# A change to a kernel

A Trainium2 kernel in Tile for eight cores. Each change is traced through the code before it is run; then its result is given, and at the end why.

## The inputs

From the reference program:

~~~python
D_MODEL = 1024
BATCH = 1
SEQ = 2048
DEPTH = 1
ATTN_HEADS = 8
HEAD_DIM = 64
ATTN_WIDTH = ATTN_HEADS * HEAD_DIM
GMLP_GROUPS = 4
GMLP_GROUP_DIM = 128
GMLP_WIDTH = GMLP_GROUPS * GMLP_GROUP_DIM
MIX_WIDTH = ATTN_WIDTH + GMLP_WIDTH
IN_WIDTH = 3 * ATTN_WIDTH + 2 * GMLP_WIDTH
CHUNK = 128
WINDOW_DILATIONS = ((128, 1), (512, 4), (2048, 16))
BLOCK = 128
D_FF = 4 * D_MODEL
EPS = 1e-6
kernel_name = "hybrid_dilated_attn_gmlp_block"
_first_inputs = setup_float32
_narrow_inputs = setup_float32
_drawn_inputs = setup_float32
def setup_float32(seed: int = 0) -> dict:
    key = jax.random.key(0)
    ks = jax.random.split(key, 16)
    f32 = jnp.float32
    def nrm(k, shape, scale):
        return jax.random.normal(k, shape, f32) * scale
    L = DEPTH
    return {
        "x": jax.random.normal(ks[0], (BATCH, SEQ, D_MODEL), f32),
        "norm1_g": 1.0 + nrm(ks[1], (L, D_MODEL), 0.02),
        "w_in": nrm(ks[2], (L, D_MODEL, IN_WIDTH), D_MODEL ** -0.5),
        "q_norm_g": 1.0 + nrm(ks[3], (L, HEAD_DIM), 0.02),
        "k_norm_g": 1.0 + nrm(ks[4], (L, HEAD_DIM), 0.02),
        "ln_v_g": 1.0 + nrm(ks[5], (L, GMLP_GROUPS, GMLP_GROUP_DIM), 0.02),
        "ln_v_b": nrm(ks[6], (L, GMLP_GROUPS, GMLP_GROUP_DIM), 0.02),
        "w_spatial": nrm(ks[7], (L, GMLP_GROUPS, CHUNK, CHUNK), CHUNK ** -0.5),
        "b_spatial": 1.0 + nrm(ks[8], (L, GMLP_GROUPS, CHUNK), 0.1),
        "attn_out_g": 1.0 + nrm(ks[9], (L, ATTN_WIDTH), 0.02),
        "gmlp_out_g": 1.0 + nrm(ks[10], (L, GMLP_WIDTH), 0.02),
        "w_out": nrm(ks[11], (L, MIX_WIDTH, D_MODEL), MIX_WIDTH ** -0.5),
        "norm2_g": 1.0 + nrm(ks[12], (L, D_MODEL), 0.02),
        "w_ff1": nrm(ks[13], (L, D_MODEL, D_FF), D_MODEL ** -0.5),
        "w_ff2": nrm(ks[14], (L, D_FF, D_MODEL), D_FF ** -0.5),
    }
def setup_float32(seed=0):
    import zlib
    import numpy as np
    out = dict(_first_inputs(seed))
    spreads = {}
    factors = {'q_norm_g': 4.551,
     'k_norm_g': 5.818,
     'ln_v_g': 8.0,
     'ln_v_b': 8.0,
     'attn_out_g': 5.419,
     'gmlp_out_g': 5.092,
     'norm2_g': 3.817}
    for name, (base, spread) in spreads.items():
        noise = np.random.default_rng([zlib.crc32(name.encode()), seed]).standard_normal(out[name].shape)
        drawn = base * np.exp(spread * noise) if base else spread * noise
        out[name] = __import__('jax').numpy.asarray(drawn.astype(out[name].dtype))
    for name, factor in factors.items():
        out[name] = (out[name] * factor).astype(out[name].dtype)
    return out
def setup_float32(seed=0):
    out = dict(_narrow_inputs(seed))
    wider = {'ln_v_g': 4.29, 'ln_v_b': 4.1, 'b_spatial': 3.53, 'attn_out_g': 3.97, 'gmlp_out_g': 3.99}
    for name, times in wider.items():
        mean = out[name].mean()
        out[name] = (mean + times * (out[name] - mean)).astype(out[name].dtype)
    return out
def setup_float32(seed=0):
    import zlib
    import numpy as np
    out = dict(_drawn_inputs(seed))
    spreads = {}
    factors = {}
    for name, (base, spread) in spreads.items():
        noise = np.random.default_rng([zlib.crc32(name.encode()), seed]).standard_normal(out[name].shape)
        drawn = base * np.exp(spread * noise) if base else spread * noise
        out[name] = __import__('jax').numpy.asarray(drawn.astype(out[name].dtype))
    for name, factor in factors.items():
        out[name] = (out[name] * factor).astype(out[name].dtype)
    return out
def setup_inputs():
    return {k: jnp.asarray(v).astype(jnp.bfloat16) for k, v in setup_float32(0).items()}
~~~

## The kernel

This version passes the check below.

~~~python
import numpy as np
import ml_dtypes
import concourse.bass as bass
from concourse import mybir
BF = mybir.dt.bfloat16
FH = mybir.dt.float16
F32 = mybir.dt.float32
ACT = mybir.ActivationFunctionType
ALU = mybir.AluOpType
E = mybir.EngineType
AX = mybir.AxisListType.X
EPS = 1e-6
LNEXP = "natural_log_exp_and_others"
NEG = -1e30
GROUPS = [list(range(8))]
def input_shard_spec():
    return {"x": (None, ("core_a", "core_b", "hbm"), None)}
def _mask_tables():
    p = np.arange(128)
    r, i = p // 32, p % 32
    t = 4 * i + r
    m = np.zeros((128, 2, 416), np.float32)
    kk = np.arange(160)
    d4 = (kk[None] >= i[:, None]) & (kk[None] <= i[:, None] + 128)
    k = np.arange(128)
    prev = k[None] >= t[:, None]
    diag = k[None] <= t[:, None]
    full = np.concatenate([d4, prev, diag], axis=1)
    m[:, 0] = np.where(full, 0.0, NEG)
    first = np.concatenate([d4, np.zeros_like(prev), diag], axis=1)
    m[:, 1] = np.where(first, 0.0, NEG)
    d16 = np.where(np.arange(32)[None] <= i[:, None], 0.0, NEG)
    q = np.arange(128)
    tri = np.concatenate([q[:, None] <= q[None], q[:, None] >= q[None]], axis=1)
    return m.reshape(128, 832), d16, np.where(tri, 0.0, NEG)
def _aug_tables():
    tok = np.arange(2048)
    c = (tok // 4) % 4
    onehot = (c[None] == np.arange(4)[:, None]).astype(np.float32)
    qp = (onehot * 32768.0).reshape(4, 16, 32, 4).transpose(0, 1, 3, 2).reshape(4, 2048)
    ka = np.where(onehot > 0, 0.0, -32768.0)
    return np.stack([qp, ka], axis=1)
def kernel(tc, ins, outs):
    nc = tc.nc
    out = outs[0]
    masks, mask16, tri = _mask_tables()
    aug = _aug_tables()
    pack = np.concatenate([np.eye(128), tri, mask16, masks], axis=1).astype(ml_dtypes.bfloat16)
    d_pack = nc.inline_tensor(pack, name="c_pack")
    d_identh = nc.inline_tensor(np.eye(128, dtype=np.float16), name="c_identh")
    d_aug = nc.inline_tensor(aug.astype(np.float16), name="c_aug")
    with (
        tc.sbuf_pool(name="w", bufs=1) as wp,
        tc.sbuf_pool(name="work", bufs=2) as kp,
        tc.psum_pool(name="ps", bufs=1) as ps,
        tc.manual_schedule(engines={E.PE, E.Activation, E.DVE, E.Pool, E.SP}),
    ):
        x = [wp.tile([128, 1024], BF, name=f"x{b}") for b in range(2)]
        for b in range(2):
            nc.sync.dma_start(x[b][:], ins["x"][0, 128 * b : 128 * b + 128, :])
        cst = wp.tile([128, 1248], BF, name="cst")
        identh = wp.tile([128, 128], FH, name="identh")
        rows = wp.tile([30, 128], BF, name="rows")
        nc.scalar.dma_start(cst[:], d_pack[:])
        nc.scalar.dma_start(identh[:], d_identh[:])
        ident, mT, mk16, mk = cst[:, 0:128], cst[:, 128:384], cst[:, 384:416], cst[:, 416:1248]
        nc.scalar.preload_act_table_set(LNEXP)
        w_in = ins["w_in"][0].rearrange("(c p) n -> p c n", p=128)
        win = {}
        for i in (0, 1, 2, 4, 3):
            win[i] = wp.tile([128, 8, 512], BF, name=f"win{i}", tag="w8", bufs=12)
            for h in range(2):
                nc.sync.dma_start(win[i][:, 4 * h : 4 * h + 4, :], w_in[:, 4 * h : 4 * h + 4, 512 * i : 512 * i + 512])
        eps = wp.tile([128, 1], F32, name="eps")
        nc.vector.memset(eps[:], EPS)
        ones = wp.tile([128, 1], BF, name="ones")
        nc.vector.memset(ones[:], 1.0)
        for name, at, n in (
            ("norm1_g", 0, 8), ("norm2_g", 8, 8), ("attn_out_g", 16, 4), ("gmlp_out_g", 20, 4),
        ):
            nc.gpsimd.dma_start(rows[at : at + n, :], ins[name][0].rearrange("(c p) -> c p", p=128))
        nc.gpsimd.dma_start(rows[24:28, :], ins["b_spatial"][0])
        for name, at in (("q_norm_g", 28), ("k_norm_g", 29)):
            nc.gpsimd.dma_start(
                rows[at : at + 1, :].rearrange("a (h d) -> a h d", h=2),
                ins[name][:, :].unsqueeze(1).to_broadcast([1, 2, 64]),
            )
        qT = wp.tile([128, 2048], FH, name="qT")
        qP = wp.tile([128, 2048], FH, name="qP")
        kT = wp.tile([128, 2048], FH, name="kT")
        kA = wp.tile([128, 2048], FH, name="kA")
        nc.gpsimd.memset(qP[64:128, :], 0.0)
        nc.gpsimd.memset(kA[64:128, :], 0.0)
        nc.gpsimd.dma_start(qP[64:68, :], d_aug[:, 0])
        nc.gpsimd.dma_start(kA[64:68, :], d_aug[:, 1])
        wsp = wp.tile([128, 4, 128], BF, name="wsp")
        nc.gpsimd.dma_start(wsp[:], ins["w_spatial"][0].rearrange("g t s -> t g s"))
        lng = wp.tile([128, 512], BF, name="lng")
        lnb = wp.tile([128, 512], BF, name="lnb")
        nc.gpsimd.dma_start(lng[:], ins["ln_v_g"][0].rearrange("g c -> (g c)").unsqueeze(0).to_broadcast([128, 512]))
        nc.gpsimd.dma_start(lnb[:], ins["ln_v_b"][0].rearrange("g c -> (g c)").unsqueeze(0).to_broadcast([128, 512]))
        nc.gpsimd.memset(qT[64:128, :], 0.0)
        nc.gpsimd.memset(kT[64:128, :], 0.0)
        nc.gpsimd.memset(kT[96:97, :], 64.0)
        V = wp.tile([128, 48, 128], BF, name="V")
        nc.gpsimd.affine_select(
            out=wsp[:], in_=wsp[:], pattern=[[0, 4], [-1, 128]], base=0, channel_multiplier=1,
            compare_op=ALU.is_ge, fill=0.0,
        )
        nc.gpsimd.memset(V[:, :, 64:128], 1.0)
        def rstd(dst, src, scale):
            nc.scalar.activation(dst, src, ACT.Ln, bias=eps[:], scale=scale)
            nc.scalar.activation(dst, dst, ACT.Exp, scale=-0.5)
        turn = [0]
        def pst(shape, dt, name):
            turn[0] += 1
            tag = ("t", "t", "p", "o")[turn[0] % 4]
            return ps.tile(shape, dt, name=name, tag=tag, bufs=2 if tag == "t" else 1)
        sends = [wp.tile([64, 8, 256], FH if i < 2 else BF, name=f"send{i}", tag="b4", bufs=7) for i in range(3)]
        hT = wp.tile([128, 8, 256], FH, name="hT", tag="b4", bufs=7)
        vT = wp.tile([64, 2048], BF, name="vT", tag="b4", bufs=7)
        s1 = [wp.tile([128, 1], F32, name=f"s1_{b}") for b in range(2)]
        hs = []
        for b in range(2):
            junk = kp.tile([128, 1024], BF, name="junk", bufs=1)
            nc.scalar.activation(junk[:], x[b][:], ACT.Square, accum_out=s1[b][:])
            rstd(s1[b][:], s1[b][:], 1.0 / 1024)
            h = kp.tile([128, 1024], FH, name="h")
            nc.vector.tensor_scalar(h[:], x[b][:], s1[b][:], None, op0=ALU.mult)
            hs.append(h)
        vec = wp.tile([128, 30], F32, name="vec")
        gq = wp.tile([128, 2], F32, name="gq")
        for b in range(2):
            for half in range(2):
                pt = pst([128, 4, 128], FH, "pt")
                for c in range(4):
                    cc = 4 * half + c
                    nc.tensor.transpose(pt[:, c, :], hs[b][:, 128 * cc : 128 * cc + 128], identh[:])
                if b == 0 and half == 0:
                    pv = ps.tile([128, 32], BF, name="pv", tag="big", bufs=2)
                    nc.tensor.transpose(pv[:, 0:30], rows[:], ident[0:30, 0:30])
                    nc.vector.tensor_copy(vec[:], pv[:, 0:30])
                    nc.vector.tensor_scalar(gq[:, 0:1], vec[:, 28:29], 0.125, None, op0=ALU.mult)
                    nc.vector.tensor_copy(gq[:, 1:2], vec[:, 29:30])
                for c in range(4):
                    cc = 4 * half + c
                    dst = hT[:, cc, 128 * b : 128 * b + 128]
                    if half:
                        nc.vector.tensor_scalar(dst, pt[:, c, :], vec[:, cc : cc + 1], None, op0=ALU.mult)
                    else:
                        nc.scalar.activation(dst, pt[:, c, :], ACT.Copy, scale=vec[:, cc : cc + 1])
        def project(i):
            pj = ps.tile([128, 2, 512], F32, name="big", bufs=2)
            for b in range(2):
                for c in range(8):
                    nc.tensor.matmul(
                        pj[:, b, :], lhsT=hT[:, c, 128 * b : 128 * b + 128], rhs=win[i][:, c, :],
                        start=c == 0, stop=c == 7,
                    )
            return pj
        def evacuate(i, pj):
            nats = []
            for b in range(2):
                nat = kp.tile([128, 512], FH if i < 2 else BF, name=f"nat{i}", tag="nat", bufs=4)
                if i < 2:
                    sq = kp.tile([128, 512], F32, name="sq", bufs=1)
                    nc.scalar.activation(sq[:], pj[:, b, :], ACT.Square)
                    ss = kp.tile([128, 8], F32, name="ss")
                    nc.vector.tensor_reduce(out=ss[:], in_=sq[:].rearrange("p (h d) -> p h d", h=8), op=ALU.add, axis=AX)
                    rstd(ss[:], ss[:], 1.0 / 64)
                    nc.vector.tensor_tensor(
                        out=nat[:].rearrange("p (h d) -> p h d", h=8),
                        in0=pj[:, b, :].rearrange("p (h d) -> p h d", h=8),
                        in1=ss[:].unsqueeze(2).to_broadcast([128, 8, 64]), op=ALU.mult,
                    )
                elif b == 0:
                    nc.scalar.activation(nat[:], pj[:, b, :], ACT.Copy)
                else:
                    nc.vector.tensor_copy(nat[:], pj[:, b, :])
                nats.append(nat)
            return nats
        def flip(i, nats):
            for b in range(2):
                pt = pst([128, 4, 128], FH if i < 2 else BF, "pt")
                for j in range(4):
                    nc.tensor.transpose(pt[:, j, :], nats[b][:, 128 * j : 128 * j + 128], identh[:] if i < 2 else ident)
                for e in range(2):
                    src = pt[64 * e : 64 * e + 64, :, :]
                    dst = sends[i][:, e::2, 128 * b : 128 * b + 128]
                    if i < 2:
                        sc = gq[64 * e : 64 * e + 64, i : i + 1]
                        if b == 0:
                            nc.vector.tensor_scalar(dst, src, sc, None, op0=ALU.mult)
                        else:
                            nc.scalar.activation(dst, src, ACT.Copy, scale=sc)
                    elif b == 0:
                        nc.vector.tensor_copy(dst, src)
                    else:
                        nc.scalar.copy(dst, src)
        recvs = [qT[0:64, :], kT[0:64, :], vT[:, :]]
        with tc.collective(replica_groups=GROUPS, shared_outs=[qT[:], kT[:], vT[:]], sems=3) as cc:
            incs = []
            def send(i):
                dst = recvs[i].rearrange("p (r f) -> p r f", r=8)
                incs.append(cc.remote_dma_broadcast_einops(
                    dst, sends[i][:], remote_sem=cc.sems[i], rearrange="R P S F -> S P R F",
                ))
            nq = evacuate(0, project(0))
            nk = evacuate(1, project(1))
            flip(0, nq)
            send(0)
            nv = evacuate(2, project(2))
            flip(1, nk)
            send(1)
            pg = project(4)
            flip(2, nv)
            send(2)
            pw = pst([128, 4, 128], BF, "pw")
            for g in range(4):
                nc.tensor.transpose(pw[:, g, :], wsp[:, g, :], ident)
            wsT = wp.tile([128, 4, 128], BF, name="wsT")
            nc.vector.tensor_copy(wsT[:], pw[:])
            pu = project(3)
            gg = wp.tile([128, 2, 512], F32, name="gg", tag="b4", bufs=7)
            uu = wp.tile([128, 2, 512], BF, name="uu")
            for b in range(2):
                nc.scalar.activation(gg[:, b, :], pg[:, b, :], ACT.Gelu_apprx_tanh)
            for b in range(2):
                nc.scalar.activation(uu[:, b, :], pu[:, b, :], ACT.Gelu_apprx_tanh)
            nc.scalar.preload_act_table_set(LNEXP)
            for i in range(3):
                cc.wait_inc(cc.sems[i], incs[i], acquire=[recvs[i]])
        wo = [wp.tile([128, 4, 1024], BF, name=f"wout{i}", tag="w8", bufs=12) for i in range(2)]
        nc.gpsimd.tensor_copy(wo[1][0:1, 0, 0:1], vT[0:1, 0:1])
        w_out = ins["w_out"][0].rearrange("(c p) n -> p c n", p=128)
        for h in (2, 3, 0, 1):
            nc.sync.dma_start(wo[h // 2][:, 2 * (h % 2) : 2 * (h % 2) + 2, :], w_out[:, 2 * h : 2 * h + 2, :])
        w1 = []
        w_ff1 = ins["w_ff1"][0].rearrange("(c p) n -> p c n", p=128)
        def load_w1(i, after=None):
            w1.append(wp.tile([128, 8, 512], BF, name=f"w1_{i}", tag="w8", bufs=12))
            if after is not None:
                nc.gpsimd.tensor_copy(w1[i][0:1, 0, 0:1], after)
            for h in range(2):
                nc.sync.dma_start(w1[i][:, 4 * h : 4 * h + 4, :], w_ff1[:, 4 * h : 4 * h + 4, 512 * i : 512 * i + 512])
        for i in range(5):
            load_w1(i)
        mF = wp.tile([128, 4, 256], BF, name="mF")
        for b in range(2):
            st = kp.tile([128, 4, 6], F32, name="st")
            mv = kp.tile([128, 4, 2], F32, name="mv")
            for g in range(4):
                nc.vector.bn_stats(st[:, g, :], gg[:, b, 128 * g : 128 * g + 128])
            for g in range(4):
                nc.vector.bn_aggr(mv[:, g, :], st[:, g, :])
            rs = kp.tile([128, 4], F32, name="rs")
            rstd(rs[:], mv[:, :, 1], 1.0)
            gn = kp.tile([128, 512], BF, name="gn")
            for g in range(4):
                nc.vector.tensor_scalar(
                    gn[:, 128 * g : 128 * g + 128], gg[:, b, 128 * g : 128 * g + 128],
                    mv[:, g, 0:1], rs[:, g : g + 1], op0=ALU.subtract, op1=ALU.mult,
                )
            nc.vector.tensor_tensor(out=gn[:], in0=gn[:], in1=lng[:], op=ALU.mult)
            nc.vector.tensor_tensor(out=gn[:], in0=gn[:], in1=lnb[:], op=ALU.add)
            pz = pst([128, 4, 128], F32, "pz")
            for g in range(4):
                nc.tensor.matmul(pz[:, g, :], lhsT=wsT[:, g, :], rhs=gn[:, 128 * g : 128 * g + 128], start=True, stop=True)
            m = kp.tile([128, 512], BF, name="m")
            for g in range(4):
                nc.vector.scalar_tensor_tensor(
                    out=m[:, 128 * g : 128 * g + 128], in0=pz[:, g, :], scalar=vec[:, 24 + g : 25 + g],
                    in1=uu[:, b, 128 * g : 128 * g + 128], op0=ALU.add, op1=ALU.mult,
                )
            junk = kp.tile([128, 1024], BF, name="junk", bufs=1)
            sm = kp.tile([128, 1], F32, name="sm")
            nc.scalar.activation(junk[:, 0:512], m[:], ACT.Square, accum_out=sm[:])
            rstd(sm[:], sm[:], 1.0 / 512)
            nc.vector.tensor_scalar(m[:], m[:], sm[:], None, op0=ALU.mult)
            pt = pst([128, 4, 128], BF, "pt")
            for g in range(4):
                nc.tensor.transpose(pt[:, g, :], m[:, 128 * g : 128 * g + 128], ident)
            nc.vector.tensor_copy(mF[:, :, 128 * b : 128 * b + 128], pt[:])
        def copy_chunk(s):
            nc.gpsimd.tensor_copy(kA[0:64, 512 * s : 512 * s + 512], kT[0:64, 512 * s : 512 * s + 512])
            nc.vector.tensor_copy(
                qP[0:64, 512 * s : 512 * s + 512].rearrange("p (b r i) -> p b r i", r=4, i=32),
                qT[0:64, 512 * s : 512 * s + 512].rearrange("p (b i r) -> p b r i", r=4, i=32),
            )
        def v_kind(kind):
            pvv = pst([128, 16, 64], BF, "pvv")
            for n in range(16):
                if kind == 0:
                    src = vT[:, 128 * n : 128 * n + 128]
                elif kind == 1:
                    r, s = n // 4, n % 4
                    src = vT[:, 512 * s + r : 512 * s + r + 509 : 4]
                else:
                    src = vT[:, n : n + 2033 : 16]
                nc.tensor.transpose(pvv[:, n, :], src, ident[0:64, 0:64])
            nc.scalar.copy(V[:, 16 * kind : 16 * kind + 16, 0:64], pvv[:])
        aT = wp.tile([64, 2048], BF, name="aT", tag="b4", bufs=7)
        negM = wp.tile([128, 16], BF, name="negM")
        perm = ident.rearrange("p (r i) -> p i r", r=4)
        def scores(b):
            S = ps.tile([128, 1024], F32, name="big", bufs=2)
            k0 = 128 if b >= 4 else 32 * b
            lo = 128 - k0
            variant = 416 if b == 0 else 0
            n16 = 32 * (b + 1)
            nc.tensor.matmul(
                S[:, 96 + lo : 512], lhsT=ident, rhs=mk[:, variant + lo : variant + 416],
                start=True, stop=False, skip_group_check=True,
            )
            nc.tensor.matmul(
                S[:, 512 + n16 - 32 : 512 + n16], lhsT=ident, rhs=mk16,
                start=True, stop=False, skip_group_check=True,
            )
            qn = qP[:, 128 * b : 128 * b + 128]
            if b == 0:
                nc.tensor.matmul(S[:, 384:512], lhsT=qn, rhs=kT[:, 0:128], start=False, stop=False, skip_group_check=True)
            else:
                nc.tensor.matmul(S[:, 256:512], lhsT=qn, rhs=kT[:, 128 * b - 128 : 128 * b + 128], start=False, stop=False, skip_group_check=True)
            for r in range(4):
                q4 = qP[:, 128 * b + 32 * r : 128 * b + 32 * r + 32]
                t0 = 128 * b - 4 * k0 + r
                nc.tensor.matmul(
                    S[32 * r : 32 * r + 32, 96 + lo : 256], lhsT=q4, rhs=kT[:, t0 : t0 + 4 * (k0 + 31) + 1 : 4],
                    start=False, stop=True, skip_group_check=True, tile_position=(0, 32 * r),
                )
            for r in range(4):
                q4 = qP[:, 128 * b + 32 * r : 128 * b + 32 * r + 32]
                nc.tensor.matmul(
                    S[32 * r : 32 * r + 32, 512 : 512 + n16], lhsT=q4, rhs=kA[:, r : r + 4 * (n16 - 1) + 1 : 4],
                    start=False, stop=True, skip_group_check=True, tile_position=(0, 32 * r),
                )
            nc.vector.tensor_reduce(out=negM[:, b : b + 1], in_=S[:, 96 + lo : 512 + n16], op=ALU.max, axis=AX, negate=True)
        def max_row(s):
            pr = ps.tile([128, 512], F32, name="p", bufs=1)
            for j in range(4):
                nc.tensor.matmul(
                    pr[96:97, 128 * j : 128 * j + 128].rearrange("p (i r) -> p i r", r=4),
                    lhsT=negM[:, 4 * s + j : 4 * s + j + 1], rhs=perm, start=True, stop=True, tile_position=(0, 96),
                )
            nc.scalar.activation(qT[96:97, 512 * s : 512 * s + 512], pr[96:97, :], ACT.Copy, scale=1.0 / 64)
        def probs(s, kind):
            st_ = ps.tile([128, 512], F32, name="t", bufs=2)
            c0 = 128 if s == 0 and kind == 1 else 0
            if kind < 4:
                h0 = 128 * (kind % 2)
                mrhs = mT[:, h0 : h0 + 128].unsqueeze(1).to_broadcast([128, (512 - c0) // 128, 128])
            else:
                mrhs = mT[:, 32 * s : 32 * s + 32].unsqueeze(1).to_broadcast([128, 16, 32])
            kw = dict(start=False, stop=True, skip_group_check=True)
            nc.tensor.matmul(st_[:, c0:512], lhsT=ident, rhs=mrhs, start=True, stop=False, skip_group_check=True)
            if kind < 2:
                for j in range(c0 // 128, 4):
                    b = 4 * s + j
                    kb = b - kind
                    nc.tensor.matmul(st_[:, 128 * j : 128 * j + 128], lhsT=kT[:, 128 * kb : 128 * kb + 128], rhs=qT[:, 128 * b : 128 * b + 128], **kw)
            elif kind < 4:
                for r in range(4):
                    qs, ks = 512 * s + r, 512 * (s - (kind - 2)) + r
                    nc.tensor.matmul(st_[:, 128 * r : 128 * r + 128], lhsT=kT[:, ks : ks + 509 : 4], rhs=qT[:, qs : qs + 509 : 4], **kw)
            else:
                for r in range(16):
                    qs = 512 * s + r
                    nc.tensor.matmul(st_[:, 32 * r : 32 * r + 32], lhsT=kT[:, r : r + 2033 : 16], rhs=qT[:, qs : qs + 497 : 16], **kw)
            P = kp.tile([128, 512], BF, name=f"P{kind}")
            nc.scalar.activation(P[:, c0:512], st_[:, c0:512], ACT.Exp)
            return P
        def mix(s, kind, P, O):
            kw = dict(stop=kind == 4, skip_group_check=True)
            if kind < 2:
                for j in range(4):
                    kb = 4 * s + j - kind
                    if kb >= 0:
                        nc.tensor.matmul(O[:, 128 * j : 128 * j + 128], lhsT=V[:, kb, :], rhs=P[:, 128 * j : 128 * j + 128], start=kind == 0 and j == 0, **kw)
            elif kind < 4:
                for r in range(4):
                    nc.tensor.matmul(O[:, r : r + 509 : 4], lhsT=V[:, 16 + 4 * r + s - (kind - 2), :], rhs=P[:, 128 * r : 128 * r + 128], start=False, **kw)
            else:
                for r in range(16):
                    nc.tensor.matmul(O[:, r : r + 497 : 16], lhsT=V[:, 32 + r, :], rhs=P[:, 32 * r : 32 * r + 32], start=False, **kw)
        copy_chunk(0)
        for b in range(4):
            scores(b)
        for kind in range(3):
            v_kind(kind)
        for s in range(4):
            max_row(s)
            if s < 3:
                copy_chunk(s + 1)
            kinds = [k for k in range(5) if not (s == 0 and k == 3)]
            O = ps.tile([128, 512], F32, name="o", bufs=1)
            pend = []
            for n, kind in enumerate(kinds):
                pend.append((kind, probs(s, kind)))
                if s < 3 and n < 4:
                    scores(4 * s + 4 + n)
                if len(pend) > 1:
                    mix(s, *pend.pop(0), O)
            mix(s, *pend.pop(0), O)
            rec = kp.tile([64, 512], F32, name="rec", bufs=1)
            nc.scalar.activation(rec[:], O[64:128, :], ACT.Ln)
            nc.scalar.activation(rec[:], rec[:], ACT.Exp, scale=-1.0)
            nc.vector.tensor_tensor(out=aT[:, 512 * s : 512 * s + 512], in0=O[0:64, :], in1=rec[:], op=ALU.mult)
        for c in (4, 5, 6, 7, 0, 1, 2, 3):
            nc.gpsimd.tensor_scalar(wo[c // 4][:, c % 4, :], wo[c // 4][:, c % 4, :], vec[:, 16 + c : 17 + c], 1.0, op0=ALU.mult, op1=ALU.mult)
        x1 = [wp.tile([128, 1024], F32, name=f"x1_{b}") for b in range(2)]
        aR = wp.tile([64, 8, 256], BF, name="aR", tag="b4", bufs=7)
        with tc.collective(replica_groups=GROUPS, shared_outs=[aR[:]], sems=1) as cc:
            inc = cc.remote_dma_broadcast_einops(
                aR[:], aT[:].rearrange("p (s f) -> p s f", s=8), remote_sem=cc.sems[0], rearrange="R P S F -> S P R F",
            )
            for b in range(2):
                po = ps.tile([128, 1024], F32, name="big", bufs=2)
                for d in range(2):
                    for c in range(4):
                        nc.tensor.matmul(po[:, 512 * d : 512 * d + 512], lhsT=mF[:, c, 128 * b : 128 * b + 128], rhs=wo[1][:, c, 512 * d : 512 * d + 512], start=c == 0, stop=c == 3)
                nc.vector.tensor_tensor(out=x1[b][:], in0=po[:], in1=x[b][:], op=ALU.add)
            cc.wait_inc(cc.sems[0], inc, acquire=[aR[:]])
        aF = wp.tile([128, 4, 256], BF, name="aF")
        nc.vector.tensor_copy(aF[0:64], aR[:, 0::2, :])
        nc.vector.tensor_copy(aF[64:128], aR[:, 1::2, :])
        w2 = ins["w_ff2"][0].rearrange("(c p) n -> p c n", p=128)
        for i in range(5, 8):
            load_w1(i, aR[0:1, 0, 0:1] if i == 5 else None)
        w2t = []
        for i in range(8):
            t = wp.tile([128, 4, 1024], BF, name=f"w2_{i}", tag="w8", bufs=12)
            for h in range(2):
                nc.sync.dma_start(t[:, 2 * h : 2 * h + 2, :], w2[:, 4 * i + 2 * h : 4 * i + 2 * h + 2, :])
            w2t.append(t)
        asq = kp.tile([128, 4, 256], BF, name="asq", tag="junk", bufs=1)
        nc.scalar.activation(asq[:], aF[:], ACT.Square)
        pq = ps.tile([128, 2], F32, name="p", bufs=1)
        for b in range(2):
            for c in range(4):
                nc.tensor.matmul(pq[:, b : b + 1], lhsT=asq[:, c, 128 * b : 128 * b + 128], rhs=ones[:], start=c == 0, stop=c == 3)
        ra = wp.tile([128, 2], F32, name="ra")
        rstd(ra[:], pq[:], 1.0 / 512)
        x2 = wp.tile([128, 2, 1024], BF, name="x2", tag="b4", bufs=7)
        x2T = wp.tile([128, 8, 256], BF, name="x2T", tag="b4", bufs=7)
        r2 = wp.tile([128, 2], F32, name="r2")
        for b in range(2):
            po = ps.tile([128, 1024], F32, name="big", bufs=2)
            for d in range(2):
                for c in range(4):
                    nc.tensor.matmul(po[:, 512 * d : 512 * d + 512], lhsT=aF[:, c, 128 * b : 128 * b + 128], rhs=wo[0][:, c, 512 * d : 512 * d + 512], start=c == 0, stop=c == 3)
            nc.vector.scalar_tensor_tensor(out=x2[:, b, :], in0=po[:], scalar=ra[:, b : b + 1], in1=x1[b][:], op0=ALU.mult, op1=ALU.add)
        for b in range(2):
            for half in range(2):
                pt = pst([128, 4, 128], BF, "pt")
                for c in range(4):
                    cc = 4 * half + c
                    nc.tensor.transpose(pt[:, c, :], x2[:, b, 128 * cc : 128 * cc + 128], ident)
                for c in range(4):
                    cc = 4 * half + c
                    dst = x2T[:, cc, 128 * b : 128 * b + 128]
                    if half:
                        nc.vector.tensor_scalar(dst, pt[:, c, :], vec[:, 8 + cc : 9 + cc], None, op0=ALU.mult)
                    else:
                        nc.scalar.activation(dst, pt[:, c, :], ACT.Copy, scale=vec[:, 8 + cc : 9 + cc])
        for b in range(2):
            junk = kp.tile([128, 1024], BF, name="junk", bufs=1)
            nc.scalar.activation(junk[:], x2[:, b, :], ACT.Square, accum_out=r2[:, b : b + 1])
        nc.vector.tensor_scalar(r2[:], r2[:], 1.0 / 1024, EPS, op0=ALU.mult, op1=ALU.add)
        nc.vector.reciprocal(r2[:], r2[:])
        fT = [wp.tile([128, 8, 256], BF, name=f"fT{i}", tag="b4", bufs=7) for i in range(4)]
        for i in range(8):
            pf = ps.tile([128, 4, 256], F32, name="big", bufs=2)
            for j in range(4):
                for c in range(8):
                    nc.tensor.matmul(pf[:, j, :], lhsT=w1[i][:, c, 128 * j : 128 * j + 128], rhs=x2T[:, c, :], start=c == 0, stop=c == 7)
            for hh in range(2):
                rl = kp.tile([128, 2, 256], BF, name="rl")
                nc.scalar.activation(rl[:], pf[:, 2 * hh : 2 * hh + 2, :], ACT.Relu)
                nc.vector.tensor_tensor(out=fT[i // 2][:, 4 * (i % 2) + 2 * hh : 4 * (i % 2) + 2 * hh + 2, :], in0=pf[:, 2 * hh : 2 * hh + 2, :], in1=rl[:], op=ALU.mult)
        og = out[0].rearrange("(r b p) d -> b p r d", b=2, p=128)
        pieces = [(b, 512 * d, 512) for b in range(2) for d in range(2)]
        res = [kp.tile([128, 512], BF, name=f"res{n}", tag=f"P{n}") for n in range(4)]
        gat = [wp.tile([128, 8, 512], BF, name=f"gat{n}", tag="w8", bufs=12) for n in range(4)]
        with tc.collective(replica_groups=GROUPS, shared_outs=[g[:] for g in gat], sems=4) as cc:
            for n, (b, d0, w) in enumerate(pieces):
                po = ps.tile([128, 512], F32, name="t", bufs=2)
                for c in range(32):
                    nc.tensor.matmul(po[:], lhsT=fT[c // 8][:, c % 8, 128 * b : 128 * b + 128], rhs=w2t[c // 4][:, c % 4, d0 : d0 + w], start=c == 0, stop=c == 31)
                nc.vector.scalar_tensor_tensor(out=res[n][:], in0=po[:], scalar=r2[:, b : b + 1], in1=x2[:, b, d0 : d0 + w], op0=ALU.mult, op1=ALU.add)
                inc = cc.remote_dma_broadcast_einops(gat[n][:], res[n][:], remote_sem=cc.sems[n], repeat="R p f -> S p R f")
                cc.wait_inc(cc.sems[n], inc, acquire=[gat[n][:]])
                nc.sync.dma_start(og[b][:, :, d0 : d0 + w], gat[n][:])
~~~

## The check

Each version is built for the chip and then run in the instruction-level simulator with its race detector on. The run must end, and the outputs must be finite and agree with the reference within bounds. A version can fail by a data race, a semaphore race, a deadlock, NaN or inf, wrong values, a read of memory that it has not written, or a refusal by the build. The simulator fills memory that was never written with NaN and refuses most reads of bytes that still belong to an earlier tile. Tile gives a tile its slot at its first write; tiles of one tag take their slots in the order in which the code first writes them, while other ready work may be reordered; a deadlock over slots is found when the kernel is built.

## Change 1, to the kernel above

~~~diff
--- before.py
+++ after.py
@@ -19,27 +19,28 @@
     p = np.arange(128)
     r, i = p // 32, p % 32
     t = 4 * i + r
-    m = np.zeros((128, 2, 416), np.float32)
-    kk = np.arange(160)
-    d4 = (kk[None] >= i[:, None]) & (kk[None] <= i[:, None] + 128)
+    kk = np.arange(32)
+    left = kk[None] >= i[:, None]
+    right = kk[None] <= i[:, None]
     k = np.arange(128)
     prev = k[None] >= t[:, None]
     diag = k[None] <= t[:, None]
-    full = np.concatenate([d4, prev, diag], axis=1)
-    m[:, 0] = np.where(full, 0.0, NEG)
-    first = np.concatenate([d4, np.zeros_like(prev), diag], axis=1)
-    m[:, 1] = np.where(first, 0.0, NEG)
-    d16 = np.where(np.arange(32)[None] <= i[:, None], 0.0, NEG)
+    none = np.zeros_like(prev)
+    m = np.concatenate([left, right, prev, diag, right, none, diag], axis=1)
+    jj = np.arange(32) % 8
+    d16 = jj[None] <= i[:, None] // 4
+    m, d16 = np.where(m, 0.0, NEG), np.where(d16, 0.0, NEG)
     q = np.arange(128)
     tri = np.concatenate([q[:, None] <= q[None], q[:, None] >= q[None]], axis=1)
-    return m.reshape(128, 832), d16, np.where(tri, 0.0, NEG)
+    return m, d16, np.where(tri, 0.0, NEG)
 def _aug_tables():
     tok = np.arange(2048)
     c = (tok // 4) % 4
     onehot = (c[None] == np.arange(4)[:, None]).astype(np.float32)
     qp = (onehot * 32768.0).reshape(4, 16, 32, 4).transpose(0, 1, 3, 2).reshape(4, 2048)
-    ka = np.where(onehot > 0, 0.0, -32768.0)
-    return np.stack([qp, ka], axis=1)
+    res = np.arange(2048) // 128
+    kd = np.where(res[None] // 4 == np.arange(4)[:, None], 0.0, -32768.0)
+    return np.stack([qp, kd], axis=1)
 def kernel(tc, ins, outs):
     nc = tc.nc
     out = outs[0]
@@ -58,12 +59,23 @@
         x = [wp.tile([128, 1024], BF, name=f"x{b}") for b in range(2)]
         for b in range(2):
             nc.sync.dma_start(x[b][:], ins["x"][0, 128 * b : 128 * b + 128, :])
-        cst = wp.tile([128, 1248], BF, name="cst")
+        cst = wp.tile([128, 1024], BF, name="cst")
         identh = wp.tile([128, 128], FH, name="identh")
         rows = wp.tile([30, 128], BF, name="rows")
+        nc.scalar.dma_start(identh[:], d_identh[:])
+        nc.scalar.dma_start(rows[0:8, :], ins["norm1_g"][0].rearrange("(c p) -> c p", p=128))
+        for eng, name, at, n in (
+            (nc.gpsimd, "norm2_g", 8, 8), (nc.gpsimd, "attn_out_g", 16, 4), (nc.scalar, "gmlp_out_g", 20, 4),
+        ):
+            eng.dma_start(rows[at : at + n, :], ins[name][0].rearrange("(c p) -> c p", p=128))
+        nc.gpsimd.dma_start(rows[24:28, :], ins["b_spatial"][0])
+        for eng, name, at in ((nc.scalar, "q_norm_g", 28), (nc.gpsimd, "k_norm_g", 29)):
+            eng.dma_start(
+                rows[at : at + 1, :].rearrange("a (h d) -> a h d", h=2),
+                ins[name][:, :].unsqueeze(1).to_broadcast([1, 2, 64]),
+            )
         nc.scalar.dma_start(cst[:], d_pack[:])
-        nc.scalar.dma_start(identh[:], d_identh[:])
-        ident, mT, mk16, mk = cst[:, 0:128], cst[:, 128:384], cst[:, 384:416], cst[:, 416:1248]
+        ident, mT, mk16, mk = cst[:, 0:128], cst[:, 128:384], cst[:, 384:416], cst[:, 416:1024]
         nc.scalar.preload_act_table_set(LNEXP)
         w_in = ins["w_in"][0].rearrange("(c p) n -> p c n", p=128)
         win = {}
@@ -75,24 +87,14 @@
         nc.vector.memset(eps[:], EPS)
         ones = wp.tile([128, 1], BF, name="ones")
         nc.vector.memset(ones[:], 1.0)
-        for name, at, n in (
-            ("norm1_g", 0, 8), ("norm2_g", 8, 8), ("attn_out_g", 16, 4), ("gmlp_out_g", 20, 4),
-        ):
-            nc.gpsimd.dma_start(rows[at : at + n, :], ins[name][0].rearrange("(c p) -> c p", p=128))
-        nc.gpsimd.dma_start(rows[24:28, :], ins["b_spatial"][0])
-        for name, at in (("q_norm_g", 28), ("k_norm_g", 29)):
-            nc.gpsimd.dma_start(
-                rows[at : at + 1, :].rearrange("a (h d) -> a h d", h=2),
-                ins[name][:, :].unsqueeze(1).to_broadcast([1, 2, 64]),
-            )
         qT = wp.tile([128, 2048], FH, name="qT")
         qP = wp.tile([128, 2048], FH, name="qP")
         kT = wp.tile([128, 2048], FH, name="kT")
-        kA = wp.tile([128, 2048], FH, name="kA")
+        kD = wp.tile([128, 2048], FH, name="kD")
         nc.gpsimd.memset(qP[64:128, :], 0.0)
-        nc.gpsimd.memset(kA[64:128, :], 0.0)
+        nc.gpsimd.memset(kD[64:128, :], 0.0)
         nc.gpsimd.dma_start(qP[64:68, :], d_aug[:, 0])
-        nc.gpsimd.dma_start(kA[64:68, :], d_aug[:, 1])
+        nc.gpsimd.dma_start(kD[64:68, :], d_aug[:, 1])
         wsp = wp.tile([128, 4, 128], BF, name="wsp")
         nc.gpsimd.dma_start(wsp[:], ins["w_spatial"][0].rearrange("g t s -> t g s"))
         lng = wp.tile([128, 512], BF, name="lng")
@@ -102,6 +104,7 @@
         nc.gpsimd.memset(qT[64:128, :], 0.0)
         nc.gpsimd.memset(kT[64:128, :], 0.0)
         nc.gpsimd.memset(kT[96:97, :], 64.0)
+        nc.gpsimd.memset(kD[96:97, :], 64.0)
         V = wp.tile([128, 48, 128], BF, name="V")
         nc.gpsimd.affine_select(
             out=wsp[:], in_=wsp[:], pattern=[[0, 4], [-1, 128]], base=0, channel_multiplier=1,
@@ -246,46 +249,65 @@
         for i in range(5):
             load_w1(i)
         mF = wp.tile([128, 4, 256], BF, name="mF")
-        for b in range(2):
-            st = kp.tile([128, 4, 6], F32, name="st")
-            mv = kp.tile([128, 4, 2], F32, name="mv")
-            for g in range(4):
-                nc.vector.bn_stats(st[:, g, :], gg[:, b, 128 * g : 128 * g + 128])
-            for g in range(4):
-                nc.vector.bn_aggr(mv[:, g, :], st[:, g, :])
-            rs = kp.tile([128, 4], F32, name="rs")
-            rstd(rs[:], mv[:, :, 1], 1.0)
-            gn = kp.tile([128, 512], BF, name="gn")
-            for g in range(4):
-                nc.vector.tensor_scalar(
-                    gn[:, 128 * g : 128 * g + 128], gg[:, b, 128 * g : 128 * g + 128],
-                    mv[:, g, 0:1], rs[:, g : g + 1], op0=ALU.subtract, op1=ALU.mult,
-                )
-            nc.vector.tensor_tensor(out=gn[:], in0=gn[:], in1=lng[:], op=ALU.mult)
-            nc.vector.tensor_tensor(out=gn[:], in0=gn[:], in1=lnb[:], op=ALU.add)
-            pz = pst([128, 4, 128], F32, "pz")
-            for g in range(4):
-                nc.tensor.matmul(pz[:, g, :], lhsT=wsT[:, g, :], rhs=gn[:, 128 * g : 128 * g + 128], start=True, stop=True)
-            m = kp.tile([128, 512], BF, name="m")
-            for g in range(4):
-                nc.vector.scalar_tensor_tensor(
-                    out=m[:, 128 * g : 128 * g + 128], in0=pz[:, g, :], scalar=vec[:, 24 + g : 25 + g],
-                    in1=uu[:, b, 128 * g : 128 * g + 128], op0=ALU.add, op1=ALU.mult,
-                )
-            junk = kp.tile([128, 1024], BF, name="junk", bufs=1)
-            sm = kp.tile([128, 1], F32, name="sm")
-            nc.scalar.activation(junk[:, 0:512], m[:], ACT.Square, accum_out=sm[:])
-            rstd(sm[:], sm[:], 1.0 / 512)
-            nc.vector.tensor_scalar(m[:], m[:], sm[:], None, op0=ALU.mult)
-            pt = pst([128, 4, 128], BF, "pt")
-            for g in range(4):
-                nc.tensor.transpose(pt[:, g, :], m[:, 128 * g : 128 * g + 128], ident)
-            nc.vector.tensor_copy(mF[:, :, 128 * b : 128 * b + 128], pt[:])
+        def gated():
+            st = [kp.tile([128, 4, 6], F32, name="st") for b in range(2)]
+            mv = [kp.tile([128, 4, 2], F32, name="mv") for b in range(2)]
+            rs = [kp.tile([128, 4], F32, name="rs") for b in range(2)]
+            sm = [kp.tile([128, 1], F32, name="sm") for b in range(2)]
+            gn = [kp.tile([128, 512], BF, name="gn") for b in range(2)]
+            m = [kp.tile([128, 512], BF, name="m") for b in range(2)]
+            for b in range(2):
+                for g in range(4):
+                    nc.vector.bn_stats(st[b][:, g, :], gg[:, b, 128 * g : 128 * g + 128])
+                for g in range(4):
+                    nc.vector.bn_aggr(mv[b][:, g, :], st[b][:, g, :])
+                yield
+                rstd(rs[b][:], mv[b][:, :, 1], 1.0)
+            yield
+            for b in range(2):
+                for g in range(4):
+                    nc.vector.tensor_scalar(
+                        gn[b][:, 128 * g : 128 * g + 128], gg[:, b, 128 * g : 128 * g + 128],
+                        mv[b][:, g, 0:1], rs[b][:, g : g + 1], op0=ALU.subtract, op1=ALU.mult,
+                    )
+                nc.gpsimd.tensor_tensor(out=gn[b][:], in0=gn[b][:], in1=lng[:], op=ALU.mult)
+                nc.gpsimd.tensor_tensor(out=gn[b][:], in0=gn[b][:], in1=lnb[:], op=ALU.add)
+                yield
+            yield
+            for b in range(2):
+                pz = ps.tile([128, 4, 128], F32, name="pz", tag="p", bufs=1)
+                for g in range(4):
+                    nc.tensor.matmul(pz[:, g, :], lhsT=wsT[:, g, :], rhs=gn[b][:, 128 * g : 128 * g + 128], start=True, stop=True)
+                for g in range(4):
+                    nc.vector.scalar_tensor_tensor(
+                        out=m[b][:, 128 * g : 128 * g + 128], in0=pz[:, g, :], scalar=vec[:, 24 + g : 25 + g],
+                        in1=uu[:, b, 128 * g : 128 * g + 128], op0=ALU.add, op1=ALU.mult,
+                    )
+                yield
+            for b in range(2):
+                junk = kp.tile([128, 1024], BF, name="junk", bufs=1)
+                nc.scalar.activation(junk[:, 0:512], m[b][:], ACT.Square, accum_out=sm[b][:])
+                rstd(sm[b][:], sm[b][:], 1.0 / 512)
+                yield
+            for b in range(2):
+                nc.gpsimd.tensor_scalar(m[b][:], m[b][:], sm[b][:], 1.0, op0=ALU.mult, op1=ALU.mult)
+            yield
+            yield
+            for b in range(2):
+                pt = ps.tile([128, 4, 128], BF, name="pt", tag="p", bufs=1)
+                for g in range(4):
+                    nc.tensor.transpose(pt[:, g, :], m[b][:, 128 * g : 128 * g + 128], ident)
+                nc.scalar.copy(mF[:, :, 128 * b : 128 * b + 128], pt[:])
+                yield
         def copy_chunk(s):
-            nc.gpsimd.tensor_copy(kA[0:64, 512 * s : 512 * s + 512], kT[0:64, 512 * s : 512 * s + 512])
             nc.vector.tensor_copy(
                 qP[0:64, 512 * s : 512 * s + 512].rearrange("p (b r i) -> p b r i", r=4, i=32),
                 qT[0:64, 512 * s : 512 * s + 512].rearrange("p (b i r) -> p b r i", r=4, i=32),
+            )
+        def copy_kd(s):
+            nc.gpsimd.tensor_copy(
+                kD[0:64, :].rearrange("p (r j) -> p r j", j=128)[:, :, 32 * s : 32 * s + 32],
+                kT[0:64, 512 * s : 512 * s + 512].rearrange("p (j r) -> p r j", r=16),
             )
         def v_kind(kind):
             pvv = pst([128, 16, 64], BF, "pvv")
@@ -306,16 +328,16 @@
             S = ps.tile([128, 1024], F32, name="big", bufs=2)
             k0 = 128 if b >= 4 else 32 * b
             lo = 128 - k0
-            variant = 416 if b == 0 else 0
+            variant = 320 if b == 0 else 32
             n16 = 32 * (b + 1)
+            kw = dict(stop=False, skip_group_check=True)
+            nc.tensor.matmul(S[:, 224:512], lhsT=ident, rhs=mk[:, variant : variant + 288], start=True, **kw)
             nc.tensor.matmul(
-                S[:, 96 + lo : 512], lhsT=ident, rhs=mk[:, variant + lo : variant + 416],
-                start=True, stop=False, skip_group_check=True,
+                S[:, 512 : 512 + n16].rearrange("p (c j) -> p c j", c=4)[:, :, 8 * b : 8 * b + 8], lhsT=ident,
+                rhs=mk16.rearrange("p (c j) -> p c j", c=4), start=True, **kw,
             )
-            nc.tensor.matmul(
-                S[:, 512 + n16 - 32 : 512 + n16], lhsT=ident, rhs=mk16,
-                start=True, stop=False, skip_group_check=True,
-            )
+            if b >= 4:
+                nc.tensor.matmul(S[:, 96:128], lhsT=ident, rhs=mk[:, 0:32], start=False, **kw)
             qn = qP[:, 128 * b : 128 * b + 128]
             if b == 0:
                 nc.tensor.matmul(S[:, 384:512], lhsT=qn, rhs=kT[:, 0:128], start=False, stop=False, skip_group_check=True)
@@ -331,7 +353,7 @@
             for r in range(4):
                 q4 = qP[:, 128 * b + 32 * r : 128 * b + 32 * r + 32]
                 nc.tensor.matmul(
-                    S[32 * r : 32 * r + 32, 512 : 512 + n16], lhsT=q4, rhs=kA[:, r : r + 4 * (n16 - 1) + 1 : 4],
+                    S[32 * r : 32 * r + 32, 512 : 512 + n16], lhsT=q4, rhs=kD[:, :].rearrange("p (c r j) -> p r c j", c=4, r=4)[:, r, :, 0 : 8 * (b + 1)],
                     start=False, stop=True, skip_group_check=True, tile_position=(0, 32 * r),
                 )
             nc.vector.tensor_reduce(out=negM[:, b : b + 1], in_=S[:, 96 + lo : 512 + n16], op=ALU.max, axis=AX, negate=True)
@@ -346,13 +368,10 @@
         def probs(s, kind):
             st_ = ps.tile([128, 512], F32, name="t", bufs=2)
             c0 = 128 if s == 0 and kind == 1 else 0
-            if kind < 4:
-                h0 = 128 * (kind % 2)
-                mrhs = mT[:, h0 : h0 + 128].unsqueeze(1).to_broadcast([128, (512 - c0) // 128, 128])
-            else:
+            kw = dict(start=kind < 4, stop=True, skip_group_check=True)
+            if kind == 4:
                 mrhs = mT[:, 32 * s : 32 * s + 32].unsqueeze(1).to_broadcast([128, 16, 32])
-            kw = dict(start=False, stop=True, skip_group_check=True)
-            nc.tensor.matmul(st_[:, c0:512], lhsT=ident, rhs=mrhs, start=True, stop=False, skip_group_check=True)
+                nc.tensor.matmul(st_[:], lhsT=ident, rhs=mrhs, start=True, stop=False, skip_group_check=True)
             if kind < 2:
                 for j in range(c0 // 128, 4):
                     b = 4 * s + j
@@ -365,9 +384,18 @@
             else:
                 for r in range(16):
                     qs = 512 * s + r
-                    nc.tensor.matmul(st_[:, 32 * r : 32 * r + 32], lhsT=kT[:, r : r + 2033 : 16], rhs=qT[:, qs : qs + 497 : 16], **kw)
-            P = kp.tile([128, 512], BF, name=f"P{kind}")
-            nc.scalar.activation(P[:, c0:512], st_[:, c0:512], ACT.Exp)
+                    nc.tensor.matmul(st_[:, 32 * r : 32 * r + 32], lhsT=kD[:, 128 * r : 128 * r + 128], rhs=qT[:, qs : qs + 497 : 16], **kw)
+            P = kp.tile([128, 512], BF, name=f"P{kind}", tag="P", bufs=4)
+            src = st_
+            if kind < 4:
+                h0 = 128 * (kind % 2)
+                src = kp.tile([128, 512], F32, name="src", bufs=3)
+                nc.vector.tensor_tensor(
+                    out=src[:, c0:512].rearrange("p (j q) -> p j q", q=128),
+                    in0=st_[:, c0:512].rearrange("p (j q) -> p j q", q=128),
+                    in1=mT[:, h0 : h0 + 128].unsqueeze(1).to_broadcast([128, (512 - c0) // 128, 128]), op=ALU.add,
+                )
+            nc.scalar.activation(P[:, c0:512], src[:, c0:512], ACT.Exp)
             return P
         def mix(s, kind, P, O):
             kw = dict(stop=kind == 4, skip_group_check=True)
@@ -382,9 +410,14 @@
             else:
                 for r in range(16):
                     nc.tensor.matmul(O[:, r : r + 497 : 16], lhsT=V[:, 32 + r, :], rhs=P[:, 32 * r : 32 * r + 32], start=False, **kw)
+        side = gated()
         copy_chunk(0)
+        copy_kd(0)
         for b in range(4):
             scores(b)
+            next(side, None)
+        for s in range(1, 4):
+            copy_kd(s)
         for kind in range(3):
             v_kind(kind)
         for s in range(4):
@@ -398,6 +431,7 @@
                 pend.append((kind, probs(s, kind)))
                 if s < 3 and n < 4:
                     scores(4 * s + 4 + n)
+                next(side, None)
                 if len(pend) > 1:
                     mix(s, *pend.pop(0), O)
             mix(s, *pend.pop(0), O)
@@ -405,6 +439,8 @@
             nc.scalar.activation(rec[:], O[64:128, :], ACT.Ln)
             nc.scalar.activation(rec[:], rec[:], ACT.Exp, scale=-1.0)
             nc.vector.tensor_tensor(out=aT[:, 512 * s : 512 * s + 512], in0=O[0:64, :], in1=rec[:], op=ALU.mult)
+        for _ in side:
+            pass
         for c in (4, 5, 6, 7, 0, 1, 2, 3):
             nc.gpsimd.tensor_scalar(wo[c // 4][:, c % 4, :], wo[c // 4][:, c % 4, :], vec[:, 16 + c : 17 + c], 1.0, op0=ALU.mult, op1=ALU.mult)
         x1 = [wp.tile([128, 1024], F32, name=f"x1_{b}") for b in range(2)]
@@ -479,7 +515,7 @@
                 nc.vector.tensor_tensor(out=fT[i // 2][:, 4 * (i % 2) + 2 * hh : 4 * (i % 2) + 2 * hh + 2, :], in0=pf[:, 2 * hh : 2 * hh + 2, :], in1=rl[:], op=ALU.mult)
         og = out[0].rearrange("(r b p) d -> b p r d", b=2, p=128)
         pieces = [(b, 512 * d, 512) for b in range(2) for d in range(2)]
-        res = [kp.tile([128, 512], BF, name=f"res{n}", tag=f"P{n}") for n in range(4)]
+        res = [kp.tile([128, 512], BF, name=f"res{n}", tag="P", bufs=4) for n in range(4)]
         gat = [wp.tile([128, 8, 512], BF, name=f"gat{n}", tag="w8", bufs=12) for n in range(4)]
         with tc.collective(replica_groups=GROUPS, shared_outs=[g[:] for g in gat], sems=4) as cc:
             for n, (b, d0, w) in enumerate(pieces):
~~~

### Trace

1. Hunks in order.
 - `_mask_tables`: the mask row becomes 608 columns; `d16` is refolded.
 - `_aug_tables`: the key half is indexed by `arange(2048) // 128`.
 - `cst` shrinks to 1024 columns; the `rows` loads move earlier and split over the scalar and gpsimd queues.
 - `kA` becomes `kD`, with a 64.0 memset on row 96.
 - The gMLP block becomes the generator `gated()`; some work moves to GpSimd, and its PSUM tiles take tag "p".
 - `copy_kd` is new.
 - `scores`: narrower mask matmuls, strided `kD` operand.
 - `probs`: masks of kinds 0 to 3 are added on VectorE into `src` (3 slots); `P` uses one tag of 4 slots; kind 4 reads `kD`.
 - Main loop: `next(side, None)` calls and a drain; `res` takes tag "P".

2. Mask widths. `[left, right, prev, diag, right, none, diag]` is 32+32+128+128+32+128+128 = 608. The pack is 128+256+32+608 = 1024, equal to `cst` and to `cst[:, 416:1024]`. Variant 32 covers right, prev, diag, 288 columns; variant 320 covers right, none, diag, also 288. The target `S[:, 224:512]` is 288 wide.

3. Does dropping the middle of the dilation-4 mask lose anything? The old `d4` allowed kk from i to i+128, with i at most 31. Columns 32..127 were always allowed; columns 0..31 need kk >= i (`left`); columns 128..159 need kk-128 <= i (`right`). `right` lands on S 224..255 and `left` on 96..127. For b=1, lo=96 and the scores begin at S 192, which is kk=96, always allowed. For b=3 they begin at 128, kk=32. Only b>=4 reaches kk=0, and there `if b >= 4` adds `left`. The masks agree.

4. Written bits in the first bank of S. The `start=True` matmul clears the whole bank on all four quadrants and sets columns 224..511. `S[:, 96:128]` with `start=False` finds clear bits, so it overwrites and sets them. The q4 matmul over 96+lo..255, on quadrant r alone, overwrites 128..223 and adds on the masked ends. The Trainium skill's PSUM page gives this per-column rule, and says matmuls complete in program order. For b=0 columns 256..383 hold only -1e30, finite. Every column of the reduction 96+lo..511 is written.

5. The second bank, b=0: n16=32, j=8, the slice 0:8 covers all 32 columns. b=5: n16=192, j=48, each of four groups masks 40..47. b=15: n16=512, j=128, masks 120..127. `mk16` is [128,4,8], matching the output. The `kD` operand "(c r j) -> r c j" at fixed r is [128,4,8(b+1)], n16 elements, at most 512. A two-dimensional output against a three-dimensional moving operand already occurs in the old mask matmul with `mrhs`; the element counts match. Unmasked columns have clear bits and are overwritten. No stale column reaches the maximum.

6. Is the class arithmetic right? A query row (r,i) is token 4i+r in block b: residue 4(i%4)+r, index 8b+i//4. `copy_kd` sends token 512s+16j+res to column 128·res+32s+j, so column group (c,r) is residue 4c+r. `jj <= i//4` is causality in the newest eight. The one-hot `c=(tok//4)%4` equals i%4, and `kd` is zero where res//4 equals that c, otherwise 32768 times -32768. Own class adds 0, the others about -1.07e9, summed in fp32. Correct.

7. Who writes `kD` before its readers? Rows 64..127 come from the memset, the DMA of `d_aug[:, 1]` on 64..67 and the row 96 memset. Rows 0..63: `copy_kd(0)` gives j 0..31 of every residue; scores(3) reads j 0..31. Copies 1 to 3 precede the s loop, so scores(4) and kind 4 find all 128. These are tracked tiles, so the cross-engine waits are generated.

8. Does row 96 or the augmentation leak? In `scores`, `qP` row 96 is zero by its memset. In kind 4, `kD` rows 64..67 meet `qT` rows that are zero, and finite times zero is zero. Row 96 gives 64 times the negated row maximum over 64, as `kT` does. Column 128r+k of `kD` is token 16k+r, the order of the former `kT[:, r::16]` and of `V` 32+r.

9. `probs` with `start=True` four times in one bank: each start clears the other columns' bits but not their data, and no matmul adds afterwards in kinds 0 to 3. Kind 4 keeps one start mask followed by adds. For s=0, kind=1, c0=128: three matmuls, and the VectorE add and Exp both begin at 128; mix starts with j=1. Columns 0..127 are not read. The add has one PSUM and one SBUF input, legal for VectorE; -1e30 plus a score stays finite and its Exp is 0.

10. Tag "P": at most two P tiles are live through `pend`, of four slots; `src` is read once. At the end four `res` tiles fill four slots after all mixes. Space: five P tags at 2 KiB become 4 KiB, `src` adds 6 KiB, `cst` loses 448 bytes. No growth.

11. Tag "p" with one slot. `pst` was called 4+6+1 = 11 times before `gated`; `v_kind` now takes turns 12, 13, 14: "t","t","p". Before, they were 16, 17, 18, the same tags. The later x2 transposes begin at 15 instead of 19, again equal mod 4. Could `pz` hold "p" while `max_row` needs it? Each `pz` and `pt` is written and fully read between two yields, and `pr` is read inside `max_row`. Every release stands earlier in program order than the next first write, so in-order engines form no cycle.

12. Generator order: yields are 2+1, 2+1, 2, 2, 2, 2 = 14, against 4+4+15 = 23 calls; the remaining loop is a safeguard. `mF` is complete before the `wo[1]` matmuls. `gn`, `m`, `sm` and the rest are two tiles each in two slots. `gg` lives longer in "b4": sends 3, hT, vT, gg, aT are seven, and `aR` as the eighth follows the drain and can take a slot already released.

13. GpSimd operands: `gn`, `lng`, `lnb`, `m`, `sm` and `kD` are all SBUF, and `tensor_scalar` has the form used on `wo`. Each core reads only its own partitions, so the no-barrier warning between Pool cores does not bite. `nc.scalar.copy` takes `pt` out of PSUM, legal.

14. The `rows` loads: 0..7, 8..15, 16..19, 20..23, 24..27, 28, 29 are disjoint and complete; `rows` and `cst` are both tracked before the `pv` transpose. No cast is involved, so the scalar queue may carry them.

15. No fault found. The riskiest access is the strided second-bank sum in `scores`, closed by its `start=True` mask clearing the bank before the `kD` matmuls. The forecast is a pass; what remains is an operand check that the lines do not show.

Verdict before the run: it passes the check (chance of passing: 90 in 100).

### Result

The version passed the check.

## Why change 1 passed

A near version read memory that it had not written, or went out of bounds:

~~~text
concourse.bass_interp.WorkerFailure: Worker process crashed during simulation: 1 (exit code 1), 2 (exit code 1), 3 (exit code 1), 4 (exit code 1), 5 (exit code 1), 6 (exit code 1), 7 (exit code 1), 8 (exit code 1)
Worker 1 raised RuntimeError: Attempt to read data for sbuf tensor kD_144 (id: 21) accessed memory that's partially uninitialized
(The other workers' errors are in this exception's `raised`, and on stderr.)
~~~

From that version to this one:

~~~diff
--- before.py
+++ after.py
@@ -301,11 +301,12 @@
                 yield
         def copy_chunk(s):
+            nc.vector.tensor_copy(
+                qP[0:64, 512 * s : 512 * s + 512].rearrange("p (b r i) -> p b r i", r=4, i=32),
+                qT[0:64, 512 * s : 512 * s + 512].rearrange("p (b i r) -> p b r i", r=4, i=32),
+            )
+        def copy_kd(s):
             nc.gpsimd.tensor_copy(
                 kD[0:64, :].rearrange("p (r j) -> p r j", j=128)[:, :, 32 * s : 32 * s + 32],
                 kT[0:64, 512 * s : 512 * s + 512].rearrange("p (j r) -> p r j", r=16),
-            )
-            nc.vector.tensor_copy(
-                qP[0:64, 512 * s : 512 * s + 512].rearrange("p (b r i) -> p b r i", r=4, i=32),
-                qT[0:64, 512 * s : 512 * s + 512].rearrange("p (b i r) -> p b r i", r=4, i=32),
             )
         def v_kind(kind):
@@ -412,7 +413,10 @@
         side = gated()
         copy_chunk(0)
+        copy_kd(0)
         for b in range(4):
             scores(b)
             next(side, None)
+        for s in range(1, 4):
+            copy_kd(s)
         for kind in range(3):
             v_kind(kind)
~~~

The likeliest place to break was kind 4. In `probs` it now reads `kD[:, 128 * r : 128 * r + 128]` for all 16 residues, already at s=0. Each `copy_kd(s)` fills only columns `32 * s : 32 * s + 32` of every residue. The line that keeps this right is `for s in range(1, 4):` with `copy_kd(s)`, placed before the main loop; with `copy_kd(0)`, all 128 columns of rows 0 to 63 are written first.

In the near version the `kD` copy stood in `copy_chunk(s)`. By kind 4 of s=0 only chunks 0 and 1 had been copied, so columns 64 to 127 of each residue were unwritten in rows 0 to 63. `scores(4)` to `scores(7)` need at most 64 columns and were served. The message names `kD` as "partially uninitialized" without naming the reader; `probs(0, 4)` is likely, as the first read past column 63.

The kernel before the change was protected differently: kind 4 read `kT`, received whole, and `scores` read `kA` only up to `r + 4 * (n16 - 1)`. The rule, that the simulator refuses most reads of never-written bytes, comes from the check and the message; the missing columns come from the code.

On a chip. No chip run of this version is shown, and a pass in the simulator leaves that open.

The trace in hindsight. The forecast was right. Step 7 decided it: it placed "Copies 1 to 3" before the s loop, so that "scores(4) and kind 4 find all 128". Recounts agree: 608 mask columns, 14 yields against 23 calls, 11 earlier `pst` turns, five P tags of 2 KiB becoming 4 KiB plus 6 KiB for `src`. Step 15 names the second-bank sum in `scores` as the riskiest access, whereas the near version's failure lay in the `kD` fill that step 7 closes. The pass settles, for the build and simulator, the operand check that step 15 left open. Step 7's "the cross-engine waits are generated" rests on Tile's tracking rather than on printed wait lines.

To carry over. When a per-chunk copy replaces a buffer that arrived whole, list which columns each reader takes at its first trip, and check that every chunk it spans is copied before that trip.
